# A change to a kernel

A Trainium2 kernel in raw Bass. Each change is traced through the code before it is run; then its result is given, and at the end why.

## The inputs

From the reference program:

~~~python
D_MODEL = 1024
BATCH = 1
SEQ = 256
DEPTH = 2
N_A_LAYERS = DEPTH // 2
N_B_LAYERS = DEPTH - N_A_LAYERS
RET_HEADS = 4
RET_QK_DIM = D_MODEL // RET_HEADS
RET_V_DIM = 2 * RET_QK_DIM
RET_CHUNK = 128
RET_THETA = 10000.0
RET_IN_WIDTH = 2 * RET_HEADS * RET_QK_DIM + 2 * RET_HEADS * RET_V_DIM
DIFF_HEADS = 8
DIFF_HEAD_DIM = D_MODEL // (2 * DIFF_HEADS)
DIFF_V_DIM = 2 * DIFF_HEAD_DIM
ROPE_THETA = 500000.0
ROPE_DIM = DIFF_HEAD_DIM // 4
Q_BLOCK = 128
PEER_HEADS = 8
PEER_N_KEYS = 128
PEER_N_EXPERTS = PEER_N_KEYS * PEER_N_KEYS
PEER_KEY_DIM = 256
PEER_TOPK = 16
PEER_CHUNK = 128
DN_ALPHA = (2 * DEPTH) ** 0.25
DN_BETA = (8 * DEPTH) ** -0.25
LN_EPS = 1e-5
DEPTH_2 = 1
CHUNK = 64
D_A = D_MODEL // 2
N_A = 64
H_A = D_A // N_A
LORA_W = max(32, int(round(1.8 * D_A ** 0.5 / 32)) * 32)
LORA_A = max(32, int(round(1.8 * D_A ** 0.5 / 32)) * 32)
LORA_G = max(32, int(round(0.6 * D_A ** 0.8 / 32)) * 32)
LNX_EPS = 64e-5
D_B = D_MODEL // 2
HD_B = 64
def setup_inputs(seed=0):
    out = dict(first_inputs(seed))
    for name, value in second_inputs(seed + 1).items():
        if name != "x":
            out[name + "_2"] = value
    return out
def setup_inputs(seed=0):
    import zlib
    import numpy as np
    out = dict(_drawn_inputs(seed))
    spreads = {}
    factors = {'diff_subln_g': 6.605,
     'rwkv_w_up_2': 8.0,
     'rwkv_a0_2': 5.395,
     'rwkv_k_k_2': 4.751,
     'rwkv_k_a_2': 3.59,
     'rwkv_lnx_g_2': 4.011,
     'rwkv_lnx_b_2': 8.0,
     'fox_q_norm_2': 7.01,
     'fox_k_norm_2': 7.829,
     'ffn2_norm_2': 3.04}
    for name, (base, spread) in spreads.items():
        noise = np.random.default_rng([zlib.crc32(name.encode()), seed]).standard_normal(out[name].shape)
        drawn = base * np.exp(spread * noise) if base else spread * noise
        out[name] = __import__('jax').numpy.asarray(drawn.astype(out[name].dtype))
    for name, factor in factors.items():
        out[name] = (out[name] * factor).astype(out[name].dtype)
    return out
~~~

## The kernel

This version passes the check below. Parts that the changes do not touch are left out, as marked.

~~~python
import math
from contextlib import ExitStack
import numpy as np
import concourse.bass as bass
from concourse import mybir
F32 = mybir.dt.float32
U32 = mybir.dt.uint32
FR = mybir.dt.float32r
F16 = mybir.dt.float16
ALU = mybir.AluOpType
ACT = mybir.ActivationFunctionType
AX = mybir.AxisListType.X
# ... lines 13 to 18 left out
LN_EPS = 1e-5
LNX_EPS = 64e-5
RMS_EPS = 1e-6
# ... lines 22 to 33 stand in the diff
COLS = {}
_n = 0
for _name, _w in (("ffn1", 8), ("mix", 8), ("ffn2", 8), ("mu", 14), ("w0", 4), ("a0", 4), ("kk", 4),
# ... lines 37 to 44 left out
for _name, _w in (("ident", 128), ("iota", 128), ("causal", 256), ("dcos", 16), ("dsin", 16), ("mhalf", 8),
# ... lines 46 to 53 left out
def weight_tiles():
    out = []
    def add(name, idx, by="V"):
        out.append((name, idx, by))
# ... lines 58 to 103 left out
TILE = {(name, idx): i for i, (name, idx, _) in enumerate(TILES)}
SPLIT = [i for i, (_, _, by) in enumerate(TILES) if by]
NTH = {i: m for m, i in enumerate(SPLIT)}
class Signal:
    def __init__(self, sem):
        self.sem, self.n, self.value = sem, 0, {}
    def done(self, ins, *name):
        ins.then_inc(self.sem, 1)
        self.n += 1
        if name:
            self.value[name] = self.n
# ... lines 115 to 122 left out
def b3(ap, shape, at):
    return ap.unsqueeze(at).broadcast_to(shape)
def as32(ap):
    return ap.bitcast(F32)
def program(nc, A, out):
    ctx = ExitStack()
    with ctx:
        def sb(name, n):
            return ctx.enter_context(nc.sbuf_tensor(name, [128, n], F32))
        def sem(name):
            return ctx.enter_context(nc.semaphore(name))
# ... lines 134 to 137 left out
        def sbr(name, n):
            return ctx.enter_context(nc.sbuf_tensor(name, [128, n], FR))
        W, WF = both("W", 32768)
# ... lines 141 to 144 left out
        oht, ohr = both("oht", 2048)
        ohh = nc.alloc_sbuf_tensor_at("oht_h", [128, 4096], F16, offset=nc.sbuf_base - 2048 * 4)
# ... lines 147 to 150 left out
        selT = sb("selT", 1024)
        fzt = sb("fzt", 256)
        norm_cols = sb("ncol", 64)[:, :]
        spare = sb("spare", 1024)
        low_halves = [spare[:, i * 256:i * 256 + 256] for i in range(4)]
        xT = xTr[:, :].rearrange("p (c t) -> p c t", c=8)
        x = xt[:, :].rearrange("p (a d) -> p a d", a=2)
        psum = [ctx.enter_context(nc.psum_tensor(f"ps{i}", [128, 512], F32))[:, :] for i in range(8)]
        def C(name, w=None):
            return con[:, CON[name]:CON[name] + (w or CONW[name])]
        ident = C("ident")
        iota = C("iota")
# ... lines 163 to 182 left out
        mm = Signal(sem("s_matmul"))
        hid = Signal(sem("s_hi"))
        lo_v = Signal(sem("s_lo_vector"))
        lo_p = Signal(sem("s_lo_gpsimd"))
        act = Signal(sem("s_scalar"))
        dve = Signal(sem("s_vector"))
        pool = Signal(sem("s_gpsimd"))
        s_arrive = [sem(f"s_weight{i}") for i in range(NR)]
        s_keys = sem("s_keys")
        s_first = sem("s_first")
        s_turned = [sem(f"s_turned_x{i}") for i in range(4)]
        x_turned = oht[:, :].rearrange("p (c t) -> p c t", c=8)
        idle_rows = selT[:, 0:384]
        s_aside = sem("s_aside")
        s_out = sem("s_out")
        load_sem = {}
        counting = [True]
        def at(signal, *name):
            return signal.sem, 0 if counting[0] else signal.value[name]
# ... lines 202 to 205 left out
        def loaded(name):
            return load_sem.get(name) or (s_out, 0)
        bank_of, held, before, emptied = {}, [None] * 8, {}, {}
        def ps(*name):
            return psum[bank_of[name]]
        def empties(signal, *name):
            emptied[name] = (signal.sem, signal.n)
        a_ = Area()
# ... lines 214 to 216 left out
        R_qk = [a_(512) for _ in range(2)]
        R_m1, R_m2, R_sT = a_(512), a_(512), a_(384)
        R_v, R_sg, R_yn = [[a_(512) for _ in range(2)] for _ in range(3)]
        R_st, R_mv, R_rr = a_(12), a_(4), a_(2)
        R_xq = [a_(512) for _ in range(2)]
        R_ygT = a_.parts(16)
        Wv = W[:, :].rearrange("p (a t) -> p a t", t=256)
# ... lines 224 to 239 stand in the diff
        D_nat = [a_(2048).rearrange("p (a d) -> p a d", a=2) for _ in range(3)]
        D_r = [a_(128).rearrange("p (a h d) -> p a h d", a=2, h=8) for _ in range(4)]
# ... lines 242 to 246 left out
        for tt in range(2):
# ... lines 248 to 251 left out
        D_rr = [a_(128)[:, 0:8] for _ in range(2)]
# ... lines 253 to 255 left out
        D_parts = (slice(0, 6), slice(6, 7), slice(7, 8))
        a_ = Area()
        F_xs = a_(2048).rearrange("p (a d) -> p a d", a=2)
        F_hid = a_.parts(22)
        F_t1, F_t2, F_t3 = ([oht[:, o:o + 256], oht[:, o + 256:o + 512]] for o in (512, 1024, 1536))
        M_xs = F_xs
        a_ = Area()
        M_BD = [a_(2048).rearrange("p (u n) -> p u n", u=16) for _ in range(5)]
# ... lines 264 to 278 left out
        F_ROWS = slice(96, 104)
# ... lines 280 to 283 left out
        a_ = Area(M_base)
# ... lines 285 to 348 left out
        def weave(parts):
            parts = list(parts)
            while parts:
# ... lines 352 to 357 left out
        def mm4(m):
            return b3(m, [128, 4, 128], 1)
# ... lines 360 to 365 left out
        def mm42(m):
            return mask(m).unsqueeze(1).unsqueeze(1).broadcast_to([128, 4, 2, 64])
        def groups(k):
            return (k % 2 * 2, k % 2 * 2 + 1)
        def inverse_turn(n):
            if n < 5:
                return [(0, n - 1)] if n else []
# ... lines 373 to 380 stand in the diff
                b = min(among, key=lambda k: taken[k])
                taken[b] = max(taken) + 1
                bank_of[name], before[name] = b, held[b]
                held[b] = name
                if before[name] is not None and not counting[0]:
                    pe.wait_ge(*emptied[before[name]])
                return psum[b]
            def keep_busy(b, n):
                for _ in range(n):
                    pe.transpose(b[:, 0:128], ident, ident)
            def parts(stage, src, nchunk, among=tuple(range(8)), first=0, ready=None, late=(), idle=0, fill=0):
                if ready is None:
                    for c in range(first, nchunk, 2):
                        b = bank(stage, "T", c, among=among)
# ... lines 395 to 398 left out
                        for j in range(2):
                            for tt in range(2):
                                ins = pe.transpose(b[:, j * 256 + tt * 128:j * 256 + tt * 128 + 128], src(tt, c + j), ident)
                        mm.done(ins, stage, "T", c)
                    return
                bs = {c: bank(stage, "T", c, among=among) for c in range(first, nchunk, 2)}
# ... lines 405 to 488 left out
            def mat_t(tiles, stage, *name, among=tuple(range(8)), first=False, behind=None):
                b = bank(*name, among=among)
                for j, i in enumerate(tiles):
                    n = NTH[i] % NH
                    o = b[:, j * 256:j * 256 + 256]
                    if first and j == 0 and stage == "x0":
                        first_tile(b, i, stage)
                        continue
                    pe.wait_ge(*low(i))
                    for k in range(8):
                        if first and j == 0 and k % 2 == 0:
                            pe.wait_ge(*at(dve, stage, "Tl", k))
                        h, l = hi[n][:, k * 128:k * 128 + 128], low_part[i % NR][:, k * 128:k * 128 + 128]
                        pe.matmul(o, h, xT[:, k, 0:256], start=k == 0, stop=False)
                        pe.matmul(o, h, xT[:, k, 256:512], start=False, stop=False)
                        ins = pe.matmul(o, l, xT[:, k, 0:256], start=False, stop=k == 7)
                    mm.done(ins, "eaten", i)
                    if j == 1:
                        mm.also(*name)
                    if behind is not None:
                        behind(j)
            def mat_w(i, stage, *name, first=False, among=tuple(range(8))):
                b = bank(*name, among=among)
                n = NTH[i] % NH
                turn = name[-1] % 2 == 1
                pe.wait_ge(*(low(i) if turn else at(hid, i)))
                for part in ((1, 0) if turn else (0, 1)):
                    if part and not turn:
                        pe.wait_ge(*low(i))
                    for k in range(8):
                        c = slice(k * 128, k * 128 + 128)
                        if first and part == turn and k % 2 == 0:
                            pe.wait_ge(*at(dve, stage, "Tl", k))
                        if part:
                            ins = pe.matmul(b[:, 0:256], low_part[i % NR][:, c], xT[:, k, 0:256], start=turn and k == 0, stop=k == 7,
                                            skip_group_check=True)
                        else:
                            ins = pe.matmul(b, hi[n][:, c], xT[:, k, :], start=not turn and k == 0, stop=k == 7, skip_group_check=True)
                mm.done(ins, "eaten", i)
                mm.also(*name)
# ... lines 529 to 632 left out
            def peer(l):
# ... lines 634 to 637 left out
                for i in range(2, 16):
                    mat_w(TILE["peer_q", l * 16 + i], ("peer", l), "peer_q", l, i)
                B7 = tuple(range(7))
                mm.done(pe.matmul(bank("peer_iota", l, among=(7,))[:, 0:128], ident, iota, start=True, stop=True), "peer_iota", l)
                pe.wait_ge(*at(dve, "peer_q", l, 15))
                pe.wait_ge(s_keys, 32 * (l + 1))
                for tt in range(2):
                    for g in range(4):
                        b = bank("peer_s", l, tt, g, among=B7)
                        for j in range(4):
                            hp = g * 4 + j
                            o = (hp % 8) * 128
                            ins = pe.matmul(b[:, j * 128:j * 128 + 128], P_qT[:, hp, tt * 128:tt * 128 + 128],
                                            P_keys[:, hp // 8 * UNIT + o:hp // 8 * UNIT + o + 128], start=True, stop=True)
# ... lines 652 to 679 stand in the diff
                HI4, LO4 = (4, 5, 6, 7), (0, 1, 2, 3)
                parts("diff", lambda tt, c: tok3(x, tt, c), 8, among=LO4, ready=lambda tt, half: normed(0, 1, tt, half),
                      late=[at(dve, "added", 0, 1)], fill=8)
# ... lines 683 to 688 left out
                def scores(tt, u, h):
                    own = (tt * 2 + u,)
                    kw = 128 * (tt + 1)
                    b = bank("diff_s", tt, h, among=own)
# ... lines 693 to 695 left out
                def weights(tt, u, h):
                    a2 = D_hd[tt, u][2]
                    b = bank("diff_t", tt, h, among=(tt * 2 + u,))
                    pe.wait_ge(*at(dve, "diff_a", tt, h))
                    for kb in range(tt + 1):
                        ins = pe.transpose(b[:, kb * 128:kb * 128 + 128], a2[:, kb * 128:kb * 128 + 128], ident)
                    mm.done(ins, "diff_t", tt, h)
                def outputs(tt, u, h):
                    aT = D_hd[tt, u][3]
                    ob = bank("diff_o", tt, h, among=(tt * 2 + u,))
# ... lines 706 to 777 left out
            def mixer():
# ... lines 779 to 786 left out
                def shift(i, behind=None):
# ... lines 788 to 794 left out
                    mat_t([TILE["in_shift", 2 * SHIFT[i] + j] for j in range(2)], "mix", "shift", i, among=RW, first=i == 0,
                          behind=behind)
# ... lines 797 to 1038 left out
        def scalar_program(a):
            todo = [0]
            def step(*args, name=(), **kw):
                a.wait_ge(act.sem, act.n)
                act.done(a.activation(*args, **kw), *name)
# ... lines 1044 to 1061 left out
            def normed(l, i):
# ... lines 1063 to 1068 left out
                for c in range(0, 8, 2):
                    a.wait_ge(*at(mm, stage, "T", c))
                    for j in range(2):
                        act.done(a.activation(xT[:, c + j, 0:256], j2(ps(stage, "T", c))[:, j, :], ACT.Identity,
                                              scale=norm_gain(l, i, c + j), bias=norm_bias(l, i, c + j)), stage, "Th", c)
# ... lines 1074 to 1093 left out
            def retention():
# ... lines 1095 to 1097 left out
                for h in range(4):
# ... lines 1099 to 1105 left out
                    for tt in range(2):
                        a.wait_ge(*at(mm, "ret_v", h))
                        act.done(a.activation(R_v[tt], ps("ret_v", h, tt), ACT.Copy), "ret_v", h, tt)
# ... lines 1109 to 1121 left out
            def peer(l):
# ... lines 1123 to 1125 left out
                for tt in range(2):
                    for g in range(4):
                        a.wait_ge(*at(mm, "peer_s", l, tt, g))
# ... lines 1129 to 1156 stand in the diff
                    if k == 126:
                        a.wait_ge(*at(dve, "gelu", l, 126))
                    if k >= 4:
                        a.wait_ge(*at(mm, "eaten", TILE["peer_v", l * 128 + k - 4]))
                    act.done(a.activation(P_prep[:, k % 4, 0:256], Wv[:, k, :], ACT.Copy), "prep", l, k)
                exps = {EXP_TILE[tt]: tt for tt in range(2)}
                for i in range(128):
                    if i in exps:
# ... lines 1165 to 1190 stand in the diff
                        prep(k + 2)
                    split(TILE["peer_v", l * 128 + k] + 2)
            def softmax(name, s, p, kw, mx, ss):
                a.wait_ge(*at(dve, "max", *name))
                for m in range(2):
                    act.done(a.activation(p[:, m, 0:kw], s[:, m, 0:kw], ACT.Exp, bias=mx[:, m:m + 1], scale=0.125,
                                          accum_out=ss[:, m:m + 1]), "exp", *name)
            def diff():
                normed(0, 1)
                def group(z, nb):
# ... lines 1201 to 1205 left out
                    for tt in range(2):
                        a.wait_ge(*at(mm, "diff_p", z, nb))
                        act.done(a.activation(D_nat[z][:, tt, nb * 512:nb * 512 + 512], ps("diff_p", z, nb, tt), ACT.Copy),
# ... lines 1209 to 1212 left out
                def weights(tt, u, h):
                    kw = 128 * (tt + 1)
                    a.wait_ge(*at(mm, "diff_t", tt, h))
                    act.done(a.activation(D_hd[tt, u][3][:, 0:kw], ps("diff_t", tt, h)[:, 0:kw], ACT.Copy), "diff_aT", tt, h)
# ... lines 1217 to 1293 left out
            def mixer():
# ... lines 1295 to 1299 left out
                def shifted(i):
# ... lines 1301 to 1303 left out
                    for j in range(2):
                        act.done(a.activation(M_P[:, p0 + j, :], ps("shift", i)[:, j * 256:j * 256 + 256], ACT.Identity,
                                              scale=pc("omu", p0 + j)), "shift", i)
# ... lines 1307 to 1343 left out
                a.wait_ge(act.sem, act.n)
# ... lines 1345 to 1437 left out
                def whole(n):
# ... lines 1439 to 1507 left out
        def vector_program(v):
            todo = [0]
            def step(fn, *args, name=()):
                if dve.n:
                    v.wait_ge(dve.sem, dve.n)
                dve.done(fn(*args), *name)
            def tt_(out, a, b, op, name=()):
                step(v.tensor_tensor, out, a, b, op, name=name)
# ... lines 1516 to 1520 left out
            def stt_(out, a, s, b, op0, op1, name=()):
                step(v.scalar_tensor_tensor, out, a, s, b, op0, op1, name=name)
# ... lines 1523 to 1527 left out
            def red_(out, a, op, name=()):
                step(v.tensor_reduce, out, a, AX, op, name=name)
# ... lines 1530 to 1655 left out
            def retention():
# ... lines 1657 to 1661 left out
                for h in range(4):
                    for z in range(2):
# ... lines 1664 to 1667 left out
                        v.wait_ge(*loaded("tables"))
# ... lines 1669 to 1672 left out
                        tt_(R_qk[z][:, 0:256], R_m1[:, 0:256], R_m1[:, 256:512], ALU.subtract)
# ... lines 1674 to 1689 left out
                    for tt in range(2):
                        ts_(R_yn[tt], ps("ret_y", h, tt), R_mv[:, tt * 2:tt * 2 + 1], R_rr[:, tt:tt + 1], ALU.subtract, ALU.mult)
# ... lines 1692 to 1695 left out
                    split(TILE["ret_out", i] + 2)
                    if i == 3:
                        parts(("ret", 3), 4, R_ygT[:, 12:16, :])
# ... lines 1699 to 1726 stand in the diff
                    sw = P_scw.rearrange("p (c n) -> p c n", c=16)
                    for c in range(16):
                        o = c * 16
                        if c % 4 == 0:
                            v.wait_ge(*at(act, "peer_s", l, tt, c // 4))
                        step(v.max, P_s16[:, o:o + 8], s[:, c, :])
                        step(v.max_index, P_i16u[:, o:o + 8], P_s16[:, o:o + 8], s[:, c, :])
                        step(v.match_replace, sw[:, c, :], P_s16[:, o:o + 8], s[:, c, :], -3e38)
                        joined_by(1.13)
                        step(v.max, P_s16[:, o + 8:o + 16], sw[:, c, :])
# ... lines 1737 to 1745 stand in the diff
                    step(v.tensor_copy, s2, sv[:, :, 1, :])
                    cd = P_cand.rearrange("p (h i j) -> p h i j", h=8, i=16)
                    tt_(cd, b3(sv[:, :, 0, :], [128, 8, 16, 16], 3), b3(s2, [128, 8, 16, 16], 2), ALU.add)
                    joined_by(3.1)
                    for h in range(8):
                        ch = P_cand[:, h * 256:h * 256 + 256]
                        o = h * 16
                        step(v.max, P_topv[:, o:o + 8], ch)
                        step(v.max_index, P_posu[:, o:o + 8], P_topv[:, o:o + 8], ch)
                        step(v.match_replace, P_cw, P_topv[:, o:o + 8], ch, -3e38)
                        joined_by(1.6)
                        step(v.max, P_topv[:, o + 8:o + 16], P_cw)
                        step(v.max_index, P_posu[:, o + 8:o + 16], P_topv[:, o + 8:o + 16], P_cw)
                        joined_by(1.06)
                    tv = P_topv.rearrange("p (h k) -> p h k", h=8)
                    e3 = P_ev.rearrange("p (h k) -> p h k", h=8)
                    step(v.tensor_copy, second[:, 0:8], tv[:, :, 0])
                    tt_(e3, tv, b3(second[:, 0:8], [128, 8, 16], 2), ALU.subtract, name=("gate_in", l, tt))
                    joined_by(0.5)
                    for z in range(2):
                        j = second.bitcast(U32)
                        if z == 0:
                            ts_(j, P_posu, 4, None, ALU.logical_shift_right)
                        else:
                            ts_(j, P_posu, 15, None, ALU.bitwise_and)
                        step(v.tensor_copy, P_jf[z], j)
                        eq = P_cand.rearrange("p (k j) -> p k j", j=16)
                        tt_(eq, b3(P_jf[z], [128, 128, 16], 2), b3(sixteen, [128, 128, 16], 1), ALU.is_equal)
                        joined_by(3.0)
# ... lines 1775 to 1790 stand in the diff
                    split(TILE["peer_q", l * 16 + i] + 2)
                    if i:
# ... lines 1793 to 1817 stand in the diff
                    step(v.tensor_tensor, wi, wi, ps("peer_u", l, i), ALU.mult, name=("gelu", l, i))
                    empties(dve, "peer_u", l, i)
                def prep(k):
# ... lines 1821 to 1846 stand in the diff
                    if k < 126:
                        prep(k + 2)
                    split(TILE["peer_v", l * 128 + k] + 2)
                    if k in (16, 20, 24, 28, 32):
                        next(whole, None)
# ... lines 1852 to 1856 left out
            def softmax_in(name, pt, s, kw, mask, mx):
                v.wait_ge(*at(mm, *name))
                tt_(s[:, :, 0:kw], pt.rearrange("p (m k) -> p m k", m=2)[:, :, 0:kw], b3(mask, [128, 2, kw], 1), ALU.add)
                empties(dve, *name)
                red_(mx, s[:, :, 0:kw], ALU.max)
            def diff():
                low_parts(0, 1, after=((4, TILE["diff_q", 2]), (6, TILE["diff_q", 3])))
                whole = gained(0, 1, gb_aside)
# ... lines 1865 to 1994 left out
            def mixer():
# ... lines 1996 to 2109 left out
                ones = C("bdones")[F_ROWS, 64:65].broadcast_to([8, 256])
# ... lines 2111 to 2114 left out
                def products(g):
                    def masked(name, dst, z):
                        v.wait_ge(*at(mm, name, g))
                        src = ps(name, g).rearrange("p (u z n) -> p z u n", u=4, z=2)[:, 1 - z].unsqueeze(2).broadcast_to([128, 4, 2, 64])
                        to = dst[:, g * 1024:g * 1024 + 1024].rearrange("p (u z k n) -> p z u k n", u=4, z=2, k=2)[:, z]
# ... lines 2120 to 2134 left out
                def joined(k):
                    lev = k // 2
                    for g in groups(k):
                        v.wait_ge(*at(mm, "dXT", lev, g))
                        if lev == 0:
                            v.wait_ge(*at(pool, "XT", 0, g))
                        tt_(g4(M_XT, g), g4(M_XT, g), ps("dXT", lev, g), ALU.add, name=("XT", lev + 1, g))
                        empties(dve, "dXT", lev, g)
# ... lines 2143 to 2192 left out
                def spread(n):
# ... lines 2194 to 2251 left out
                def gated(k):
                    gv = M_ga[:, k // 2, k % 2 * 512:k % 2 * 512 + 512]
                    v.wait_ge(*at(mm, "rw_out", "out", k))
                    tt_(gv, gv, ps("rw_out", k), ALU.mult)
                    empties(dve, "rw_out", k)
# ... lines 2257 to 2299 left out
        def gpsimd_program(p):
            todo = [0]
            def load(name, pairs, first=()):
                if name not in load_sem:
                    load_sem[name] = (sem(f"s_load{len(load_sem)}"), 16 * len(pairs))
# ... lines 2305 to 2308 left out
            def gains(l, i, *after):
                r = (l * 2 + i) * 2
                to = gb_aside if (l, i) == (0, 1) else gbt
                load(("gb", l, i), [(to[:, 0:1024], prow(r, 1024)), (to[:, 1024:2048], prow(r + 1, 1024))], [at(*after)])
# ... lines 2313 to 2319 left out
            def power(v, *name):
                mh = C("mhalf", 1)
                shape = list(v.shape)
                p.wait_ge(*at(dve, "var", *name))
                pool.done(p.tensor_tensor(v, v, mh.broadcast_to(shape) if len(shape) == 2 else b3(mh, shape, 1), ALU.pow),
# ... lines 2325 to 2328 left out
            def shift(l, i):
                p.wait_ge(pool.sem, pool.n)
# ... lines 2331 to 2335 left out
            def low_parts(l, i):
                stage = NEXT[l, i]
                for c in range(8):
                    if c not in BY_VECTOR:
                        p.wait_ge(*at(act, stage, "Th", c // 2 * 2))
                        p.wait_ge(*at(dve, stage, "whole", c))
                        pool.done(p.tensor_tensor(xT[:, c, 256:512], L_whole[:, c, :], as32(xT[:, c, 0:256]), ALU.subtract),
                                  stage, "Tl", c)
            def peer(l):
                low_parts(l, 0)
                for i in range(128):
                    split(TILE["peer_u", l * 128 + i] + 2)
                gains(l, 0, mm, "peer_u", l, 126)
                if l:
                    gains(l, 1, dve, "natural", l, 0)
                split(TILE["peer_v", l * 128 + 127] + 1)
                if not l:
                    load("diff", [(D_lamt, prow(9, 256))], [at(dve, "prep", 0, 127)])
                    norm_roots(0, 1)
# ... lines 2355 to 2361 left out
                p.wait_ge(pool.sem, pool.n)
                pool.done(p.tensor_tensor(xv, xv, gbt[:, 1536:2048], ALU.add), "norm", 1, 1, 1)
                power(rs_r[:, 1:2], "ln", 1, 1, 1)
            n = CONW["ident"]
            p.wait_ge(*arrived(1))
            load("tables", [(tabs[:, 0:1024], A["rtab"][:, 0:1024])])
# ... lines 2368 to 2378 left out
            for m in range(2):
                p.wait_ge(pool.sem, pool.n)
                pool.done(p.memset(D_kT[m][64 - m * 64:128 - m * 64], 0.0), "zero_k")
            p.wait_ge(pool.sem, pool.n)
# ... lines 2383 to 2398 left out
            for m in range(2):
                p.wait_ge(pool.sem, pool.n)
                pool.done(p.memset(M_fkT[m][64 - m * 64:128 - m * 64], 0.0), "zero_fox")
            p.wait_ge(pool.sem, pool.n)
# ... lines 2403 to 2405 left out
            for g in range(4):
                p.wait_ge(*at(dve, "LB", g))
                pool.done(p.tensor_tensor(blocks(g4(M_XT, g)), of_four(M_LB, g), mm42(2), ALU.mult))
                p.wait_ge(pool.sem, pool.n)
# ... lines 2410 to 2476 left out
    put("iota", np.tile(np.arange(128, dtype=f), (128, 1)))
# ... lines 2478 to 2488 left out
def tables():
    f = np.float32
    pos = np.arange(T, dtype=f)
    lin = np.linspace(0.0, 1.0, 128, dtype=f)
    fr = (f(1.0) / (f(10000.0) ** lin)).astype(f)
    ang = (pos[:, None] * fr[None, :]).astype(f)
    cos, sin = np.cos(ang).T.astype(f), np.sin(ang).T.astype(f)
    lg = np.log(f(1.0) - np.exp2(f(-5.0) - np.arange(4, dtype=f))).astype(f)
    ar = np.arange(128, dtype=f)
    ms = []
    for h in range(4):
        rel = ar[None, :] - ar[:, None]
        dm = np.where(rel >= 0, np.exp(np.maximum(rel, 0) * lg[h]), 0).astype(f)
        kd = np.exp((f(127.0) - ar) * lg[h]).astype(f)
        qd = np.exp((ar + f(1.0)) * lg[h]).astype(f)
        ms.append(np.concatenate([dm, kd[:, None] * qd[None, :], dm], 1) * f(0.0625))
    rtab = np.concatenate([cos, sin, sin, cos] + ms, 1).astype(f)
    p = np.arange(128)
    s, t = p[:, None] % 64, p[None, :] % 64
    same = p[:, None] // 64 == p[None, :] // 64
    out = [same & (s < t), same & (s <= t)]
    def lev(row, c, b):
        return same & (row // (2 * b) == c // (2 * b)) & ((row // b) % 2 == 1) & ((c // b) % 2 == 0)
    out.append(lev(t, s, 1))
    for q in range(1, 6):
        out.append(lev(t, s, 1 << q))
    mtab = np.concatenate([-out[0].astype(f), out[1].astype(f)] + [(o[:, :64] | o[:, 64:]).astype(f) for o in out[2:]], 1)
    return rtab, mtab
# ... lines 2517 to 2574 left out
        "peer_u": np.concatenate([tiles_t(v["peer_u"][l].T)
                                  for l in range(2)]),
# ... lines 2577 to 2598 left out
~~~

## The check

Each version is built for the chip and then run in the instruction-level simulator with its race detector on. The run must end, and the outputs must be finite and agree with the reference within bounds. A version can fail by a data race, a semaphore race, a deadlock, NaN or inf, wrong values, a read of memory that it has not written, or a refusal by the build. The simulator fills memory that was never written with NaN and refuses most reads of bytes that still belong to an earlier tile.

## Change 1, to the kernel above

~~~diff
--- before.py
+++ after.py
@@ -22,12 +22,14 @@
 NEG = -1e30
 DECAY = -math.exp(-0.5)
 LAM_INIT = 0.8 - 0.6 * math.exp(-0.3)
-PEER_A0 = 69
+PEER_A0 = 84
 SHIFT = (6, 2, 3, 0, 1, 4, 5)
 ROUNDS = 14
 WARM = 8
-GATE_TILE = 62
-U_WIDE = 44
+GATE_TILE = 64
+PICK_TILE = 63
+EXP_TILE = (27, 57)
+TWO_GATES = (80, 100, 112)
 TILE_US = 2.77
 JOIN_LEAD = 5.0
 GATE_SCALE = 2.0 ** 14
@@ -224,16 +226,16 @@
         a_ = Area(PEER_A0 * 256)
         P_qT = a_(4096).rearrange("p (c t) -> p c t", c=16)
         P_sc = [a_(2048) for _ in range(2)]
-        P_scw, P_cand, P_cw, P_s16, P_i16f = a_(2048), a_(2048), a_(256), a_(256), a_(256)
-        P_topv, P_ev = a_(128), a_(128)
-        P_jf = [a_(128) for _ in range(2)]
-        P_ssum, P_rinv = a_(8), a_(8)
-        P_picks = [[a_(128) for _ in range(3)] for _ in range(2)]
-        P_i16u, P_posu, P_ju = a_(256).bitcast(U32), a_(128).bitcast(U32), a_(128).bitcast(U32)
+        P_scw, P_cw, P_s16, P_topv, P_i16u = a_(2048), a_(256), a_(256), a_(128), a_(256).bitcast(U32)
+        P_cand = oht[:, :]
+        P_ev, P_jf, P_posu = selT[:, 0:128], [selT[:, o:o + 128] for o in (128, 256)], selT[:, 384:512].bitcast(U32)
+        P_iota2 = selT[:, 512:640].bitcast(F16).rearrange("p (n s) -> p n s", s=2)
+        P_ident = selT[:, 640:704].bitcast(F16)
+        P_ssum = selT[:, 704:712]
+        P_picks = [z.bitcast(F16).rearrange("p (z n) -> p z n", z=4) for z in (selT[:, 768:1024], fzt[:, :])]
         P_keys = W[:, 0:2 * UNIT]
-        sv4 = selT[:, :].rearrange("p (z t) -> p z t", z=4)
-        P_oh = [ohh[:, q * 1536:q * 1536 + 1536].rearrange("p (s z n) -> p s z n", s=4, z=3) for q in range(2)]
-        P_w16 = ohh[:, 3072:3200]
+        P_equal, P_hot = [[ohh[:, o + q * 2048:o + q * 2048 + 1024].rearrange("p (j z n s) -> p j z n s", j=2, z=2, s=2)
+                           for q in range(2)] for o in (0, 1024)]
         P_prep = ohr[:, :].rearrange("p (s t) -> p s t", s=4)
         a_ = Area()
         D_lamt, D_lp, D_ls = a_(256), a_(128), a_(128)
@@ -373,8 +375,19 @@
             return [((n - 5) // 2 + 1, g) for g in groups(n - 5)] if n < 13 else []
         def fox_turn(n):
             return [((n - 1) // 4, (n - 1) % 4)] if 0 < n < 9 else []
-        EXP_TILE, PICK_TILE = (27, 56), (42, 60)
-        P_ONES = [(GATE_TILE + 8 * j, min(GATE_TILE + 8 * j + 8, PEER_A0 + 40)) for j in range(6)]
+        FREE_AT = {100: 0, 104: 0, 108: 1, 112: 1, 116: 1, 120: 1, 124: 2}
+        P_ONES = {4 + 4 * j: GATE_TILE + 4 * j for j in range(12)}
+        P_ONES.update({52: 112, 54: 116, 56: 120, 59: 124})
+        GELU_AT = {}
+        for _i in range(0, 126, 2):
+            GELU_AT.setdefault({GATE_TILE - 6: _i + 5, GATE_TILE - 4: _i + 4}.get(_i, _i + (6 if _i < GATE_TILE - 6 else 3)), []).append(_i)
+        GATES, _g = {}, 0
+        for _i in range(GATE_TILE, 128):
+            GATES[_i] = [g for g in range(_g, _g + 1 + (_i in TWO_GATES)) if g < 64]
+            _g += len(GATES[_i])
+        def tables(l):
+            t = psum[bank_of["peer_pick", l]].bitcast(F16).rearrange("p (w j z s) -> p w j z s", w=2, z=2, s=2)
+            return t[:, 0], t[:, 1]
         def tensor_program(pe):
             taken = [-1] * 8
             def bank(*name, among=tuple(range(8))):
@@ -652,28 +665,24 @@
                         mm.done(ins, "peer_s", l, tt, g)
                 def gate(g):
                     b = bank("peer_g", l, g, among=B7)
-                    pe.wait_ge(*at(dve, "spread", l, g))
-                    pe.wait_ge(*at(act, "hot", l, g))
-                    hot = P_oh[g % 2]
-                    for s in range(4):
+                    pe.wait_ge(*at(dve, "hot", l, g))
+                    equal, hot = P_equal[g % 2], P_hot[g % 2]
+                    for t in range(4):
+                        j, q = t // 2, t % 2
                         for z in range(2):
-                            ins = pe.matmul(b[:, s * 128:s * 128 + 128], hot[:, s, 2, :], hot[:, s, 1 - z, :], start=z == 0, stop=z == 1)
+                            ins = pe.matmul(b[:, t * 128:t * 128 + 128], equal[:, j, 1, :, q], hot[:, j, z, :, q], start=z == 0, stop=z == 1)
                     mm.done(ins, "peer_g", l, g)
-                for i in range(0, 128, 2):
-                    for tt in range(2):
-                        if i == PICK_TILE[tt]:
-                            b = bank("peer_pick", l, tt, among=B7)
-                            pe.wait_ge(*at(dve, "picks", l, tt))
-                            for z in range(3):
-                                ins = pe.transpose(b[:, z * 128:z * 128 + 128], P_picks[tt][z], ident)
-                            mm.done(ins, "peer_pick", l, tt)
-                    if i < U_WIDE:
-                        for j in range(i, i + 2):
-                            mat_w(TILE["peer_u", l * 128 + j], None, "peer_u", l, j, among=B7)
-                        continue
-                    g = i - GATE_TILE
-                    mat_t([TILE["peer_u", l * 128 + i + j] for j in range(2)], None, "peer_u", l, i, among=B7,
-                          behind=(lambda j: gate(g + j)) if 0 <= g < 64 else None)
+                for i in range(128):
+                    if i == PICK_TILE:
+                        bank("peer_pick", l, among=(7,))
+                        pe.wait_ge(*at(dve, "picks", l, 1))
+                        for tt in range(2):
+                            for z in range(4):
+                                ins = pe.transpose(tables(l)[z // 2][:, tt * 64:tt * 64 + 64, z % 2, :], P_picks[tt][:, z, :], P_ident)
+                        mm.done(ins, "peer_pick", l)
+                    mat_w(TILE["peer_u", l * 128 + i], None, "peer_u", l, i, among=B7)
+                    for g in GATES.get(i, ()):
+                        gate(g)
                 mat_out(("peer_v", l), [TILE["peer_v", l * 128 + i] for i in range(128)], lambda k: P_prep[:, k % 4, :],
                         lambda k: [at(dve, "prep", l, k)])
             def diff():
@@ -1129,28 +1138,14 @@
                         act.done(a.activation(P_sc[tt][:, g * 512:g * 512 + 512], ps("peer_s", l, tt, g), ACT.Copy), "peer_s", l, tt, g)
                         empties(act, "peer_s", l, tt, g)
                 def gelu(i):
-                    if i < U_WIDE:
-                        w = W[:, i * 256:i * 256 + 512]
-                        a.wait_ge(*at(dve, "joined", l, i + 1))
-                        act.done(a.activation(w, w, ACT.Gelu_apprx_tanh), "gelu", l, i)
-                        return
-                    a.wait_ge(*at(mm, "peer_u", l, i))
-                    b = ps("peer_u", l, i)
-                    act.done(a.activation(W[:, i * 256:i * 256 + 512] if i < GATE_TILE else b, b, ACT.Gelu_apprx_tanh), "gelu", l, i)
-                    if i < GATE_TILE:
-                        empties(act, "peer_u", l, i)
+                    a.wait_ge(*at(dve, "joined", l, i + 1))
+                    w = W[:, i * 256:i * 256 + 512] if i < GATE_TILE else ps("peer_u", l, i)
+                    act.done(a.activation(w, w, ACT.Gelu_apprx_tanh), "gelu", l, i)
                 def low_half(i):
                     if i >= 4:
                         a.wait_ge(*at(dve, "joined", l, i - 4))
                     a.wait_ge(*at(mm, "peer_u", l, i))
                     act.done(a.activation(low_halves[i % 4], ps("peer_u", l, i)[:, 256:512], ACT.Copy), "low_half", l, i)
-                def scaled_hots(g):
-                    a.wait_ge(*at(dve, "equal", l, g))
-                    for q in range(2):
-                        hot, tk = P_oh[g % 2], g * 4 + q
-                        act.done(a.activation(hot[:, q, 1, :], hot[:, q, 0, :], ACT.Copy, scale=sv4[:, 3, tk:tk + 1]))
-                        a.wait_ge(act.sem, act.n)
-                        act.done(a.activation(hot[:, q, 0, :], hot[:, q, 0, :], ACT.Copy, scale=sv4[:, 2, tk:tk + 1]), "hot", l, g)
                 def prep(k):
                     if k == 0:
                         a.wait_ge(*at(dve, "gated", l, 63))
@@ -1165,26 +1160,24 @@
                         a.wait_ge(*at(dve, "gate_in", l, exps[i]))
                         act.done(a.activation(P_ev, P_ev, ACT.Exp), "gate_exp", l, exps[i])
                     split(TILE["peer_u", l * 128 + i] + 2)
-                    if i == GATE_TILE:
-                        scaled_hots(0)
-                        scaled_hots(1)
-                    if 1 <= i <= U_WIDE:
+                    if i % 2 == 0:
+                        if i:
+                            low_half(i - 1)
+                        for p in GELU_AT.get(i, ()):
+                            gelu(p)
+                    else:
+                        for p in GELU_AT.get(i, ()):
+                            gelu(p)
                         low_half(i - 1)
-                    if i % 2 == 0:
-                        if 0 <= i - 6 < U_WIDE:
-                            gelu(i - 6)
-                        if i - 2 >= U_WIDE:
-                            gelu(i - 2)
-                    if 1 < i - GATE_TILE + 1 < 64:
-                        scaled_hots(i - GATE_TILE + 1)
-                    if 46 <= i < 58 and i % 2:
-                        t0, t1 = P_ONES[(i - 47) // 2]
-                        a.wait_ge(*at(dve, "sixteen", l, 1))
-                        n = (t1 - t0) * 2
-                        act.done(a.activation(W[:, t0 * 256:t1 * 256].rearrange("p (n i) -> p n i", n=n), b3(iota, [128, n, 128], 1),
+                    if i in P_ONES:
+                        t = P_ONES[i]
+                        if t in FREE_AT:
+                            a.wait_ge(*(at(dve, "gate_in", l, 1) if FREE_AT[t] == 2 else at(dve, "sixteen", l, FREE_AT[t])))
+                        act.done(a.activation(W[:, t * 256:t * 256 + 1024].rearrange("p (n i) -> p n i", n=8), b3(iota, [128, 8, 128], 1),
                                               ACT.Identity, bias=1.0, scale=0.0), "ones", l)
                 prep(0)
                 prep(1)
+                low_half(127)
                 gelu(126)
                 for k in range(128):
                     if k < 126:
@@ -1699,28 +1692,26 @@
                 v.wait_ge(s_first, 48)
                 layer_norm_start("ret_out", 0, 0)
                 split(TILE["peer_q", 1])
+            def joined(l, i):
+                v.wait_ge(*at(act, "low_half", l, i))
+                to = W[:, i * 256:i * 256 + 256]
+                if i >= GATE_TILE:
+                    to = ps("peer_u", l, i - i % 2)[:, i % 2 * 256:i % 2 * 256 + 256]
+                tt_(to, ps("peer_u", l, i)[:, 0:256], low_halves[i % 4], ALU.add, name=("joined", l, i))
+                if i < GATE_TILE or i % 2:
+                    empties(dve, "peer_u", l, i)
             def topk(l):
                 io = ps("peer_iota", l)
                 sixteen, index, second = io[:, 0:16], io[:, 128:384], io[:, 384:512]
                 spent, joined_tiles = [0.0], [0]
-                def joined(i):
-                    v.wait_ge(*at(act, "low_half", l, i))
-                    tt_(W[:, i * 256:i * 256 + 256], ps("peer_u", l, i)[:, 0:256], low_halves[i % 4], ALU.add, name=("joined", l, i))
-                    empties(dve, "peer_u", l, i)
                 def joined_by(us):
                     spent[0] += us
-                    while joined_tiles[0] < U_WIDE and spent[0] > JOIN_LEAD + TILE_US * joined_tiles[0]:
-                        joined(joined_tiles[0])
+                    while joined_tiles[0] < GATE_TILE and spent[0] > JOIN_LEAD + TILE_US * joined_tiles[0]:
+                        joined(l, joined_tiles[0])
                         joined_tiles[0] += 1
                         spent[0] += 0.45
-                def picked(tt):
-                    v.wait_ge(*at(mm, "peer_pick", l, tt))
-                    b, t = ps("peer_pick", l, tt), slice(tt * 128, tt * 128 + 128)
-                    step(v.tensor_copy, sv4[:, 0:2, t], b[:, 0:256].rearrange("p (z t) -> p z t", z=2))
-                    step(v.tensor_copy, P_w16, b[:, 256:384])
-                    step(v.tensor_copy, sv4[:, 3, t], P_w16)
-                    tt_(sv4[:, 2, t], b[:, 256:384], sv4[:, 3, t], ALU.subtract, name=("picked", l, tt))
-                    empties(dve, "peer_pick", l, tt)
+                step(v.tensor_copy, P_iota2, b3(iota, [128, 128, 2], 2))
+                step(v.tensor_copy, P_ident, ident)
                 v.wait_ge(*at(mm, "peer_iota", l))
                 for tt in range(2):
                     s = P_sc[tt].rearrange("p (c n) -> p c n", c=16)
@@ -1737,9 +1728,6 @@
                         step(v.max_index, P_i16u[:, o + 8:o + 16], P_s16[:, o + 8:o + 16], sw[:, c, :])
                         joined_by(0.73)
                     step(v.tensor_copy, index, P_i16u, name=("sixteen", l, tt))
-                    if tt:
-                        picked(0)
-                        joined_by(1.8)
                     sv = P_s16.rearrange("p (h z n) -> p h z n", h=8, z=2)
                     iv = index.rearrange("p (h z n) -> p h z n", h=8, z=2)
                     s2 = second.rearrange("p (h n) -> p h n", h=8)
@@ -1775,16 +1763,18 @@
                         eh = P_cand.rearrange("p (h k j) -> p h k j", h=8, k=16)
                         tt_(eh, eh, b3(iv[:, :, z, :], [128, 8, 16, 16], 2), ALU.mult)
                         joined_by(2.35)
-                        red_(P_picks[tt][z], eq, ALU.add)
+                        red_(P_picks[tt][:, z, :], eq, ALU.add)
                         joined_by(2.35)
                     v.wait_ge(*at(act, "gate_exp", l, tt))
                     red_(P_ssum, e3, ALU.add)
                     step(v.reciprocal, second[:, 0:8], P_ssum)
-                    stt_(P_picks[tt][2].rearrange("p (h k) -> p h k", h=8), e3, GATE_SCALE, b3(second[:, 0:8], [128, 8, 16], 2),
-                         ALU.mult, ALU.mult, name=("picks", l, tt))
-                    joined_by(1.0)
-                assert joined_tiles[0] == U_WIDE
-                picked(1)
+                    stt_(e3, e3, GATE_SCALE, b3(second[:, 0:8], [128, 8, 16], 2), ALU.mult, ALU.mult)
+                    step(v.tensor_copy, P_picks[tt][:, 2, :], P_ev)
+                    tt_(P_picks[tt][:, 3, :], P_ev, P_picks[tt][:, 2, :], ALU.subtract, name=("picks", l, tt))
+                    if tt:
+                        empties(dve, "peer_iota", l)
+                    joined_by(1.6)
+                return joined_tiles[0]
             def peer(l):
                 low_parts(l, 0)
                 for i in range(16):
@@ -1793,25 +1783,16 @@
                         halves(P_qT[:, i - 1, :], "peer_q", l, i - 1, done=("peer_q", l, i - 1))
                 halves(P_qT[:, 15, :], "peer_q", l, 15, done=("peer_q", l, 15))
                 split(TILE["peer_u", l * 128 + 2])
-                topk(l)
-                io = ps("peer_iota", l)[:, 0:128]
+                first = topk(l)
                 def one_hots(g):
-                    hot = P_oh[g % 2]
-                    if g < 2:
-                        v.wait_ge(*at(dve, "picked", l, 1))
-                        v.wait_ge(*at(mm, "peer_iota", l))
-                    else:
-                        v.wait_ge(*at(mm, "peer_g", l, g - 2))
-                    t = slice(g * 4, g * 4 + 4)
-                    of_two = sv4[:, 0:2, t].rearrange("p z s -> p s z")[:, 0:2].unsqueeze(3).broadcast_to([128, 2, 2, 128])
-                    dve.done(v.tensor_tensor(hot[:, 0:2, 0:3:2, :], io.unsqueeze(1).unsqueeze(1).broadcast_to([128, 2, 2, 128]), of_two,
+                    v.wait_ge(*(at(mm, "peer_g", l, g - 2) if g >= 2 else at(mm, "peer_pick", l)))
+                    index, gates = (z[:, g * 2:g * 2 + 2] for z in tables(l))
+                    equal, shape = P_equal[g % 2], [128, 2, 2, 128, 2]
+                    dve.done(v.tensor_tensor(equal, P_iota2.unsqueeze(1).unsqueeze(1).broadcast_to(shape), index.unsqueeze(3).broadcast_to(shape),
                                              ALU.is_equal), "equal", l, g)
-                    dve.done(v.tensor_tensor(hot[:, 2:4, 2, :], b3(io, [128, 2, 128], 1), b3(sv4[:, 1, g * 4 + 2:g * 4 + 4], [128, 2, 128], 2),
-                                             ALU.is_equal))
-                    for q in range(2, 4):
-                        tk = g * 4 + q
-                        dve.done(v.scalar_tensor_tensor(hot[:, q, 0:2, :], b3(io, [128, 2, 128], 1), sv4[:, 0, tk:tk + 1],
-                                                        b3(sv4[:, 2:4, tk], [128, 2, 128], 2), ALU.is_equal, ALU.mult), "spread", l, g)
+                    v.wait_ge(dve.sem, dve.n)
+                    dve.done(v.tensor_tensor(P_hot[g % 2], equal[:, :, 0].unsqueeze(2).broadcast_to(shape), gates.unsqueeze(3).broadcast_to(shape),
+                                             ALU.mult), "hot", l, g)
                 def weigh(i):
                     v.wait_ge(*at(act, "gelu", l, i))
                     wi = W[:, i * 256:i * 256 + 512]
@@ -1821,26 +1802,34 @@
                     v.wait_ge(*at(act, "prep", l, k))
                     hi_part = P_prep[:, k % 4, :]
                     dve.done(v.tensor_tensor(hi_part[:, 256:512], Wv[:, k, :], as32(hi_part[:, 0:256]), ALU.subtract), "prep", l, k)
-                one_hots(0)
-                one_hots(1)
-                step(v.memset, W[:, P_ONES[-1][1] * 256:], 1.0)
-                v.wait_ge(*at(act, "ones", l))
-                v.wait_ge(*at(act, "gelu", l, GATE_TILE - 2))
-                for g in range(64):
+                def gated(g):
                     wg = Wv[:, :, g * 4:g * 4 + 4]
                     v.wait_ge(*at(mm, "peer_g", l, g))
                     stt_(wg, ps("peer_g", l, g).rearrange("p (s a) -> p a s", s=4), 1.0 / GATE_SCALE, wg, ALU.mult, ALU.mult,
                          name=("gated", l, g))
                     empties(dve, "peer_g", l, g)
-                    if g < 62:
-                        one_hots(g + 2)
-                    if g % 2 == 0 and g:
-                        weigh(GATE_TILE + g - 2)
-                empties(dve, "peer_iota", l)
-                for i in range(GATE_TILE + 62, 126, 2):
-                    weigh(i)
+                for i in range(first, GATE_TILE - 1):
+                    joined(l, i)
+                one_hots(0)
+                one_hots(1)
+                joined(l, GATE_TILE - 1)
+                v.wait_ge(*at(act, "ones", l))
+                v.wait_ge(*at(act, "gelu", l, GATE_TILE - 2))
+                for i in range(GATE_TILE, 127):
+                    for g in GATES[i]:
+                        gated(g)
+                        if g == GATES[i][0]:
+                            joined(l, i)
+                        if g < 62:
+                            one_hots(g + 2)
+                    if not GATES[i]:
+                        joined(l, i)
+                    if i % 2 == 0 and i > GATE_TILE:
+                        weigh(i - 2)
+                empties(dve, "peer_pick", l)
                 prep(0)
                 prep(1)
+                joined(l, 127)
                 weigh(126)
                 whole = gained(l, 0, gbt)
                 for k in range(127):
~~~

### Trace

**Step 1. Hunks in order.**
- Constants: PEER_A0 69→84, GATE_TILE 62→64, one PICK_TILE=63, EXP_TILE=(27,57), TWO_GATES. U_WIDE goes.
- Buffers: P_cand moves to `oht`. P_ev, P_jf, P_posu, P_ssum and the picks move to `selT`/`fzt`, where P_iota2 and P_ident are new. P_equal and P_hot are fp16 views of `ohh`.
- Schedule tables FREE_AT, P_ONES, GELU_AT, GATES, and `tables(l)`, an fp16 view of the "peer_pick" bank.
- PE: `gate` waits only "hot"; eight fp16 transposes go into bank 7; every tile uses `mat_w`.
- ACT: every tile gets `low_half`; `scaled_hots` is removed; the ones-fill starts earlier.
- DVE: `joined` covers all 128 tiles and `picked` goes; fp16 picks, two-instruction one-hots, a new gate loop.

**Step 2. Do the new views fit?** From tile 84: P_qT takes 84–99, P_sc 100–107 and 108–115, P_scw 116–123. Then 256+256+128+256 = 896 columns from tile 124, under 1024. In `selT`: 0–127, 128–383, 384–511, 512–639 (256 fp16), 640–703 (128 fp16), 704–711, 768–1023 (512 fp16); nothing overlaps. In `ohh`: equal 0, hot 1024, equal 2048, hot 3072, each 1024 long, ending at 4096. It fits.

**Step 3. Can ones overwrite live scratch?** The fills at i=4,8,…,48 write t=64,…,108; i=52,54,56,59 write 112,116,120,124, so tiles 64–127 are covered. t=84..96 overlap P_qT, but ACT has already waited for all eight "peer_s" groups, so PE has finished with it. t=100,104 wait "sixteen",0, after the last read of P_sc[0]. t=108..120 wait "sixteen",1, after P_sc[1] and P_scw. t=124 waits "gate_in",1, whose own instruction is the last reader of P_topv; P_cw and P_s16 are read earlier. The dropped memset is covered by t=124.

**Step 4. Do ACT's early waits deadlock with `joined_by`?** With non-join time T, tile k is joined once T > 5 + 2.32k. One sort of 16 columns costs 16×1.86 = 29.76. At "sixteen",0, k reaches 10. At "gate_in",0, T=54.14, so k=21; `low_half(21)` runs at ACT iteration 22, before iteration 27 waits. At "sixteen",1, T=101.4 and k=41, iteration 42, before iteration 48. At "gate_in",1, T=125.78 and k=52, iteration 53, before 57. Before the second "gate_exp" wait, k=58, iteration 59, after the exp at 57; at 59 the `low_half` precedes the ones-fill, and that fill's event is already past. `first` becomes 60. No cycle here.

**Step 5. The pick turn.** PE at i=63 takes bank 7, whose holder "peer_iota" is emptied right after picks 1; it then waits "picks",l,1. DVE needs only joins up to 58 before that. P_iota2 and P_ident are written at the start of `topk`, before picks on the same counter. Next DVE joins 59..62; `low_half(62)` is in iteration 63, behind `gelu(58)`, which needs joined 59. Then `one_hots(0)` waits "peer_pick".

Is the transpose output legal? Each is [128,64,2], step 4 elements, runs of two. The Trainium skill's PSUM page says 2-byte transposes write pairs as one 4-byte word, and runs of even length on 4-byte boundaries land at their own addresses. Here w starts at 0 or 512, j steps 4, z steps 2: all even. Eight transposes fill all 1024 fp16 slots, so nothing unwritten is read. Clearing of written bits harms nothing, since none accumulates.

**Step 6. One-hot operands.** `index.unsqueeze(3)` has j step 4, z step 2, n step 0, s step 1. The j and z merge, leaving three free dims. P_iota2 merges to [0,2][0,2][1,256]; `equal[:, :, 0]` to [512,2][0,2][1,256]; outputs are contiguous. The DVE page on scalar operands names `s3s3d3_tt` as three 3-D patterns, so the shapes fit once merged; whether the builder merges is not printed. Each instruction has just one PSUM input. `v.wait_ge(dve.sem, dve.n)` orders the read of equal. Reuse of slot g%2 waits "peer_g",g-2.

The values: token g·4+2j+q goes to output columns t=2j+q. Stationary is the z=1 one-hot, moving the z=0 one-hot times the high and residual gate, as before. Indices up to 127 are exact in fp16, and the residual restores the gate's precision.

**Step 7. A reduction into fp16.** `red_(P_picks[tt][:, z, :], eq, ALU.add)` adds into an fp16 output. Would a builder check refuse it? The sums have a single non-zero term, so the value is exact. No permission for low precision is printed, lines 134 to 137 are left out, and the Trainium skill does not say. It remains a risk and not a finding.

**Step 8. PSUM joins.** For i≥64, even i writes its own bank columns 0–255 after `low_half(i)`; odd i writes columns 256–511 of bank i-1 after `low_half(i)`, which is behind `low_half(i-1)` on ACT's counter. `gelu(i)` waits joined i+1, and `weigh(i)` waits gelu. ACT and DVE never share that bank at once. Each `joined` has one PSUM and one SBUF input. Low slots wait joined(i-4).

**Step 9. Seven banks with gates.** Order u64,g0,u65,g1,u66,g2,u67; g3 takes u64's bank, needing `weigh(64)` in DVE iteration 66. That needs `gelu(64)`, at ACT iteration 67, and `low_half(66)` after it. `gelu(64)` needs only joined 65, so both proceed.

At a double gate: u78,g14,u79,g15,u80,g16,g17, then u81 takes u78's bank. `weigh(78)` needs `gelu(78)` at ACT iteration 81, behind the split of tile 83. With PE stopped before u81, that split needs a hi slot last used by tile 80 or older, so NH of at least 3. NH is left out. 100 and 112 have the same parity. One gate per i plus three extra puts g=63 at i=124; 125–127 are empty.

**Step 10. Start and end of the gate loop.** `gelu(62)` runs at iteration 65 before `low_half(64)`; its need, joined 63, precedes the DVE wait. At the end, ACT does gelu 124 and low_half 126 at iteration 127, then `prep(0)`, `prep(1)`, `low_half(127)`, `gelu(126)`. DVE does prep 0, prep 1, joined 127, weigh 126: the same order. `prep(0)` overwrites `ohr` only after "gated",63, so PE has read the last hots. P_cand in `oht` is likewise finished before `one_hots(0)`. The gelu of tile 126 precedes prep 126.

**Step 11. Forecast.** No fault follows from the printed lines. Open risks are the fp16 reduction, the merging of four free dims, and NH at the double gates. The riskiest new access is DVE's fp16 read of bank 7, closed by `at(mm, "peer_pick", l)` and, for PE's overwrite, by `empties(dve, "peer_iota", l)`. A pass is expected.

Verdict before the run: it passes the check (chance of passing: 66 in 100).

### Result

The version was refused by the build.

~~~text
ValueError: Not accumulating in float32! This might be a precision bug. Fix or silence `with nc.allow_low_precision(reason=...):`
  line 1786, in peer: first = topk(l)
  line 1766, in topk: red_(P_picks[tt][:, z, :], eq, ALU.add)
  line 1522, in red_: step(v.tensor_reduce, out, a, AX, op, name=name)
  line 1506, in step: dve.done(fn(*args), *name)
~~~

## Trying a fix

Step 7 found this fault. Line 1766 reduces `eq` straight into the fp16 view `P_picks[tt][:, z, :]`, and `tensor_reduce` refuses an accumulation outside float32. The repair needs a float32 sum, then a copy; `P_jf[z]` is free after its compare. No other printed reduction writes fp16.

~~~diff
--- before.py
+++ after.py
@@ -1764,5 +1764,6 @@
                         tt_(eh, eh, b3(iv[:, :, z, :], [128, 8, 16, 16], 2), ALU.mult)
                         joined_by(2.35)
-                        red_(P_picks[tt][:, z, :], eq, ALU.add)
+                        red_(P_jf[z], eq, ALU.add)
+                        step(v.tensor_copy, P_picks[tt][:, z, :], P_jf[z])
                         joined_by(2.35)
                     v.wait_ge(*at(act, "gate_exp", l, tt))
~~~

The sum now lands in 128 float32 columns whose last reader, the `is_equal` compare, has finished, because `step` waits for every earlier vector instruction. The copy is exact for indices up to 127 and precedes "picks". No space is added and the join schedule keeps its counts. The refusal could have hidden another one, such as the merging of four free dims in `one_hots`, or an NH too small at the double gates; a pass is still likelier. Chance of passing: 72 in 100.

The patched version failed with a data race.

~~~text
RaceCondition: Single-core race (core 0)
WRITE(xT) without proper synchronization with prior op READ(xT_r_56) which is PE instruction #3918, but this WRITE is only synchronized with PE instructions through #3917. The current op is SDMA packets on SWDGE queue 0 (qPoolDynamic) engines 0,1,2,3,4,5,6,7,8,9,10,11,12,13,14,15 (#5 on engine 0).
Prior Instruction I-18920 :  PE Matmult wait:S[s_lo_gpsimd]>=126 out=[dt.float32@ps0_set:[[512, 128], [1, 256]]] in=[dt.float32r@xT_r_56_set:[[4096, 128], [1, 256]], dt.float32r@ring3_r_53_set:[[1024, 128], [1, 128]]] start_tensor_calc=True stop_tensor_calc=False tile_size=(128, 128) tile_position=(0, 0) 
[cut]
~~~

### A second try, on top of the first

The fp16 refusal is gone; the run shows a race that it had hidden. A pool-queue DMA writes `xT` while synchronized with PE only through #3917, and #3918 reads `xT`. The message is cut before naming the DMA's line. `gains(l, 0, mm, "peer_u", l, 126)` is the likely issuer, with `gbt` likely laid over `xT`. Formerly `mat_t` gave name 126 after the second tile of its pair, so that wait covered tile 127. Now `mat_w` signals each tile alone. #3918 starts a group with a 128-column slice of `ring3` and 256 columns of `xT`, as the low-first turn of odd tile 127 does. The repair must wait for the last reader, "peer_u", l, 127. Mending this one wait keeps `mat_w` for every tile.

~~~diff
--- before.py
+++ after.py
@@ -2336,5 +2336,5 @@
                 for i in range(128):
                     split(TILE["peer_u", l * 128 + i] + 2)
-                gains(l, 0, mm, "peer_u", l, 126)
+                gains(l, 0, mm, "peer_u", l, 127)
                 if l:
                     gains(l, 1, dve, "natural", l, 0)
~~~

`mm.also` records the name for tile 127 after its last matmul, so the load follows every read of `xT` by the u tiles. GpSimd has passed its splits for these tiles before it waits, and tile 127 needs only those and banks freed by the vector engine, so no cycle appears. A similar pair-wide wait in a left-out line, or wrong values, could still show. Chance of passing: 80 in 100.

The patched version passed the check.

The run confirms both patches together, on the simulator and not on a chip. They cure both faults: each index sum is now float32 before its fp16 copy, and the gain load gives up its overlap with tile 127. That `gbt` lies over `xT` was a guess at left-out lines, and the run does not prove it. The first try's "Step 7 found this fault" says too much: step 7 named the line and left it open as a risk. The second try's "tile 127 needs only those" overstates: the scalar program also calls `split` for the u tiles.

## Why change 1 failed

The builder's rule decides: an add-reduction must write float32 unless a permission surrounds the call, whatever the values are. Before the change `P_picks` was made of float32 `a_(128)` columns, so the same call was accepted.

The second fault is one of order. A DMA that overwrites an operand must be ordered after the last matmul that reads it. Until the change, "peer_u", l, 126 was recorded after both tiles of the pair, since `mat_t` calls `mm.also(*name)` at j == 1, and that protected the load.

On a chip. The build refuses this version, so no program exists and nothing reaches a chip.

The trace in hindsight. Step 7 reached the exact line and asked the right question, then closed it as "a risk and not a finding". It argued from the value: one non-zero term is exact. The builder judges the output dtype, not the data. The check counts a refusal by the build as a failure, the diff printed the bitcast to `F16`, and no permission surrounded the printed call. Step 7 left open that one might stand in the left-out lines 134 to 137; the refusal shows that none covers this call.

Step 11 carried this into "No fault follows from the printed lines". The trace also never followed the new meaning of "peer_u", l, 126 to the wait in `gains`, although step 1 notes that every tile now uses `mat_w`; that race showed once the program was built. The merging of free dims in step 6 and NH in step 9 were left open; the patched version keeps those lines, builds and ends its run.

The join counts of step 4 (10, 21, 41, 52, 58, then `first` of 60) recount correctly. Step 3 is loose where it says that t=124 covers the dropped memset: that memset began at tile 109, and the fills from t=108 to t=124 together cover it.

To carry over. When a change turns a buffer from float32 into an fp16 view, look for every add-reduction that writes it; exact values do not satisfy a builder check that goes by dtype. When it splits a paired signal into one per tile, follow each wait on the old name, on every engine and DMA queue.
